# A change to a kernel

A Trainium2 kernel in Tile. Each change is traced through the code before it is run; then its result is given, and at the end why.

## The inputs

From the reference program:

~~~python
D_MODEL = 1024
BATCH = 1
SEQ = 2048
DEPTH = 2
DEC_BATCH = 1
DEC_SEQ = 512
PAST_LEN = 128
GLA_HEADS = 4
GLA_DK = 128
GLA_DV = 128
GLA_KW = GLA_HEADS * GLA_DK
GLA_WIDTH = GLA_HEADS * GLA_DV
GLA_RANK = 16
GLA_TAU = 16.0
GLA_CHUNK = 64
SWA_HEADS = 8
SWA_KV_HEADS = 2
SWA_GROUP = SWA_HEADS // SWA_KV_HEADS
SWA_HD = 64
SWA_WIDTH = SWA_HEADS * SWA_HD
SWA_KVW = SWA_KV_HEADS * SWA_HD
WINDOW = 128
BLOCK = 128
REL_BUCKETS = 32
REL_MAX_DIST = 128
CONV_WIDTH = D_MODEL
CONV_K = 3
DN_ALPHA = (2 * DEPTH) ** 0.25
DN_BETA = (8 * DEPTH) ** -0.25
LN_EPS = 1e-5
NORM_EPS = 1e-6
N_EVEN = (DEPTH + 1) // 2
N_ODD = DEPTH // 2
EVEN_SPLITS = (GLA_KW, GLA_KW, GLA_WIDTH, GLA_WIDTH, 2 * GLA_RANK, SWA_WIDTH, SWA_KVW, SWA_KVW, SWA_WIDTH)
EVEN_IN = sum(EVEN_SPLITS)
EVEN_MIX = GLA_WIDTH + SWA_WIDTH
ODD_IN = 4 * CONV_WIDTH
kernel_name = "hybrid_gla_swa_shortconv_encoder"
_drawn_inputs = setup_inputs
def setup_inputs(seed: int = 0) -> dict:
    key = jax.random.key(seed)
    ks = jax.random.split(key, 20)
    nrm = lambda k, shape, s: jax.random.normal(k, shape, jnp.float32) * s
    return {
        "x_prompt": nrm(ks[0], (BATCH, SEQ, D_MODEL), 1.0),
        "x_sample": nrm(ks[1], (DEC_BATCH, DEC_SEQ, D_MODEL), 1.0),
        "w_in_even": nrm(ks[2], (N_EVEN, D_MODEL, EVEN_IN), D_MODEL ** -0.5),
        "gla_w_up_fwd": nrm(ks[3], (N_EVEN, GLA_RANK, GLA_KW), GLA_RANK ** -0.5),
        "gla_b_fwd": nrm(ks[4], (N_EVEN, GLA_KW), 0.01),
        "gla_w_up_bwd": nrm(ks[5], (N_EVEN, GLA_RANK, GLA_KW), GLA_RANK ** -0.5),
        "gla_b_bwd": nrm(ks[6], (N_EVEN, GLA_KW), 0.01),
        "gla_norm_g": 1.0 + nrm(ks[7], (N_EVEN, GLA_DV), 0.01),
        "swa_sink": nrm(ks[8], (N_EVEN, SWA_HEADS), 0.5),
        "rel_bias": nrm(ks[9], (REL_BUCKETS, SWA_HEADS), 0.5),
        "w_out_even": nrm(ks[10], (N_EVEN, EVEN_MIX, D_MODEL), EVEN_MIX ** -0.5 * DN_BETA),
        "w_in_odd": nrm(ks[11], (N_ODD, D_MODEL, ODD_IN), D_MODEL ** -0.5),
        "conv_w": nrm(ks[12], (N_ODD, CONV_K, CONV_WIDTH), CONV_K ** -0.5),
        "w_out_odd": nrm(ks[13], (N_ODD, CONV_WIDTH, D_MODEL), CONV_WIDTH ** -0.5 * DN_BETA),
        "ln_g": 1.0 + nrm(ks[14], (DEPTH, D_MODEL), 0.01),
        "ln_b": nrm(ks[15], (DEPTH, D_MODEL), 0.01),
    }
def setup_inputs(seed=0):
    import zlib
    import numpy as np
    out = dict(_drawn_inputs(seed))
    spreads = {}
    factors = {'gla_w_up_fwd': 4.976,
     'gla_b_fwd': 26.457,
     'gla_w_up_bwd': 4.897,
     'gla_b_bwd': 24.829,
     'gla_norm_g': 27.114,
     'swa_sink': 64.0,
     'rel_bias': 7.166,
     'ln_g': 3.842,
     'ln_b': 3.696}
    for name, (base, spread) in spreads.items():
        noise = np.random.default_rng([zlib.crc32(name.encode()), seed]).standard_normal(out[name].shape)
        drawn = base * np.exp(spread * noise) if base else spread * noise
        out[name] = jnp.asarray(drawn.astype(out[name].dtype))
    for name, factor in factors.items():
        out[name] = (out[name] * factor).astype(out[name].dtype)
    return out
~~~

## The kernel

This version passes the check below.

~~~python
import math
import numpy as np
import concourse.bass as bass
import concourse.bacc as bacc
import concourse.tile as tile
from concourse import mybir
from concourse.bass_utils import run_bass_kernel_spmd
F32 = mybir.dt.float32
F32R = mybir.dt.float32r
I32 = mybir.dt.int32
AF = mybir.ActivationFunctionType
ALU = mybir.AluOpType
PSUM = bass.MemoryType.PSUM
D = 1024
SEQ = 2048
DSEQ = 512
T = SEQ + DSEQ
NG = T // 512
NC = T // 128
ALPHA = 4.0 ** 0.25
LN_EPS = 1e-5
NORM_EPS = 1e-6
NEG = -1e30
LEVELS = (1, 2, 4, 8)
def make_layout(i):
    f = np.float32
    a = {}
    x = np.concatenate([np.asarray(i["x_prompt"])[0], np.asarray(i["x_sample"])[0]], 0)
    a["x"] = x
    a["xT"] = np.ascontiguousarray(x.reshape(NG, 512, 2, 4, 128).transpose(0, 2, 4, 3, 1))
    w = np.asarray(i["w_in_even"])[0]
    qa, ka, va, za, gd, qb, kb, vb, zb = np.split(w, np.cumsum([512, 512, 512, 512, 32, 512, 128, 128]), axis=1)
    zbp = zb.reshape(D, 2, 4, 64).transpose(0, 2, 1, 3).reshape(D, 512)
    ch = np.concatenate([ka, qa, kb, qb, za, zbp], 1)
    a["w_ch"] = np.ascontiguousarray(ch.reshape(8, 128, 21, 128).transpose(2, 1, 0, 3))
    tk = np.concatenate([va, vb, gd], 1)
    a["w_tok"] = np.ascontiguousarray(tk.reshape(4, 2, 128, 2, 336).transpose(3, 0, 2, 1, 4))
    for nm, wu, b, o in (("up_b", "gla_w_up_bwd", "gla_b_bwd", 16), ("up_f", "gla_w_up_fwd", "gla_b_fwd", 0)):
        s = np.zeros((128, 512), f)
        for r in range(3):
            s[32 * r + o:32 * r + o + 16] = np.asarray(i[wu])[0]
        s[96] = np.asarray(i[b])[0]
        s[97] = np.asarray(i[b])[0]
        a[nm] = s
    wo = np.asarray(i["w_out_even"])[0]
    wob = wo[512:].reshape(2, 4, 64, D).transpose(1, 0, 2, 3).reshape(512, D)
    wo = np.concatenate([wo[:512], wob], 0)
    lay_out = lambda m: np.ascontiguousarray(m.reshape(4, 2, 128, 2, 512).transpose(3, 0, 2, 1, 4))
    a["w_oe"] = lay_out(wo)
    bg, cg, h, z = np.split(np.asarray(i["w_in_odd"])[0], 4, axis=1)
    od = np.stack([m.reshape(8, 128, 8, 128).transpose(2, 1, 0, 3) for m in (z, cg, h, bg)], 1)
    a["w_od"] = np.ascontiguousarray(od)
    a["w_oo"] = lay_out(np.asarray(i["w_out_odd"])[0])
    a["conv"] = np.ascontiguousarray(np.asarray(i["conv_w"])[0].reshape(3, 8, 128).transpose(2, 1, 0))
    a["norm_g"] = np.asarray(i["gla_norm_g"])[0].reshape(128, 1)
    a["sink"] = np.ascontiguousarray(np.broadcast_to(np.asarray(i["swa_sink"])[0], (128, 8)))
    a["relb"] = np.asarray(i["rel_bias"])
    a["ln_g"] = np.asarray(i["ln_g"])
    a["ln_b"] = np.asarray(i["ln_b"])
    a["ident"] = np.eye(128, dtype=f)
    m = np.zeros((128, 4, 32), np.int32)
    j = np.arange(128)[:, None] % 32
    ii = np.arange(32)[None, :]
    for n, s in enumerate(LEVELS):
        m[:, n] = (j // (2 * s) == ii // (2 * s)) & (j // s != ii // s)
    a["lmask"] = m
    r = np.arange(512) - 255
    n = np.abs(r)
    large = 8 + (np.log(np.maximum(n, 1) / 8) / np.log(128 / 8) * 8).astype(np.int32)
    bucket = (r > 0) * 16 + np.where(n < 8, n, np.minimum(large, 15))
    oh = np.zeros((32, 512), f)
    ok = n <= 128
    oh[bucket[ok], np.arange(512)[ok]] = 1.0
    a["onehot"] = oh
    a["mline"] = np.ascontiguousarray(np.broadcast_to(np.where(ok, 0.0, NEG).astype(f), (8, 512)))
    hl = np.zeros((128, 2), f)
    hl[:64, 0] = 1.0
    hl[96, 0] = 1.0
    hl[64:96, 1] = 1.0
    hl[97, 1] = 1.0
    a["hl"] = hl
    return a
def mk(t, off, dims):
    b = t[:]
    return bass.AP(b.tensor, b.offset + off, [list(b.ap[0])] + [list(d) for d in dims])
class Urgent:
    def __init__(self, tc, engine):
        self.tc, self.engine = tc, engine
    def __getattr__(self, name):
        f = getattr(self.engine, name)
        def call(*a, **k):
            with self.tc.high_priority(1000000):
                return f(*a, **k)
        return call
class Engines:
    def __init__(self, tc, nc, tensor):
        self.tensor = Urgent(tc, nc.tensor) if tensor else nc.tensor
        self.vector, self.scalar, self.gpsimd, self.sync = (
            Urgent(tc, e) for e in (nc.vector, nc.scalar, nc.gpsimd, nc.sync))
class Trunk:
    def __init__(self, tc, nc, I, y_out, ctx):
        self.tc, self.nc, self.I, self.y_out = tc, nc, I, y_out
        self.dense = Engines(tc, nc, False)
        self.first = Engines(tc, nc, True)
        P = lambda name, bufs, **k: ctx.enter_context(tc.tile_pool(name=name, bufs=bufs, **k))
        self.const = P("const", 1)
        self.stp = P("stp", 8)
        self.wp = P("wp", 2)
        self.yp = P("yp", 4)
        self.e2 = P("e2p", 1)
        self.md = P("mdp", 5)
        self.mg = P("mgp", 5)
        self.ms = P("msp", 3)
        self.small = P("small", 3)
        self.acc = P("acc", 4, space=PSUM)
        self.psg = P("psg", 2, space=PSUM)
        self.pss = P("pss", 2, space=PSUM)
        dr = lambda n, s: nc.dram_tensor(n, s, F32, kind="Internal").ap()
        self.q_s = dr("q_s", (NC, 128, 512))
        self.k_s = dr("k_s", (NC, 128, 512))
        self.d_s = dr("d_s", (NC, 128, 2, 512))
        self.v_s = dr("v_s", (NC, 128, 512))
        self.ga_s = dr("ga_s", (NC, 128, 512))
        self.gb_s = dr("gb_s", (NC, 128, 512))
        self.qb_s = dr("qb_s", (NC, 64, 8, 128))
        self.kb_s = dr("kb_s", (64, 2, T))
        self.vb_s = dr("vb_s", (NC, 128, 128))
        self.sb_s = dr("sb_s", (NC, 128, 512))
        self.line_s = dr("line_s", (8, 512))
        self.bias_s = dr("bias_s", (8, 128, 512))
        self.up = None
        self.mix_s = dr("mix_s", (NG, 2, 128, 4, 512))
        self.x1_s = dr("x1_s", (T, D))
        self.sf = {}
    def pd(self, shape=(128, 512), dt=F32):
        return self.acc.tile(list(shape), dt, tag="acc", name="acc")
    def pg(self, shape=(128, 512), dt=F32):
        return self.psg.tile(list(shape), dt, tag="psg", name="psg")
    def pw(self, shape=(128, 512), dt=F32):
        return self.pss.tile(list(shape), dt, tag="pss", name="pss")
    def m2(self, shape=(128, 512), dt=F32):
        return self.md.tile(list(shape), dt, tag="md", name="md")
    def mG(self, shape=(128, 512), dt=F32):
        return self.mg.tile(list(shape), dt, tag="mg", name="mg")
    def mS(self, shape=(128, 512), dt=F32):
        return self.ms.tile(list(shape), dt, tag="ms", name="ms")
    def sm(self, shape, tag, dt=F32):
        return self.small.tile(list(shape), dt, tag=tag, name=tag)
    def weight(self, src, n=1024):
        nc = self.dense
        raw = self.wp.tile([128, 1024], F32, tag="ws", name="ws", bufs=3)[:, :n]
        nc.sync.dma_start(raw, src)
        hi = self.wp.tile([128, 1024], F32R, tag="wh", name="wh")[:, :n]
        lo = self.wp.tile([128, 1024], F32R, tag="wl", name="wl")[:, :n]
        nc.scalar.copy(hi, raw)
        nc.gpsimd.tensor_tensor(lo, raw, hi.bitcast(F32), op=ALU.subtract)
        return hi, lo
    def split(self, src, hi, lo):
        nc = self.dense
        r = self.m2()
        nc.sync.dma_start(r[:], src)
        nc.scalar.copy(hi, r[:])
        nc.vector.tensor_tensor(lo, r[:], hi.bitcast(F32), op=ALU.subtract)
    def dense_ch(self, src, xh, xl):
        nc = self.dense
        wh, wl = self.weight(src.rearrange("p k c -> p (k c)"))
        p = self.acc.tile([128, 512], F32, tag="acc", name="acc")
        for k in range(8):
            c = slice(k * 128, k * 128 + 128)
            nc.tensor.matmul(p[:], wh[:, c], xh(k), start=(k == 0), stop=False)
            nc.tensor.matmul(p[:], wh[:, c], xl(k), start=False, stop=False)
        for k in range(8):
            c = slice(k * 128, k * 128 + 128)
            nc.tensor.matmul(p[:], wl[:, c], xh(k), start=False, stop=(k == 7))
        return p
    def dense_tok(self, src, n, tiles):
        nc = self.dense
        out = []
        for i, t in enumerate(tiles):
            out.append(self.acc.tile([128, 512], F32, tag="acc", name="acc")[:, :n] if i < 4 else self.pw()[:, :n])
        for kc in range(4):
            wh, wl = self.weight(src[kc].rearrange("p k c -> p (k c)"), 2 * n)
            ks = [(2 * kc + kk, slice(kk * n, kk * n + n)) for kk in range(2)]
            def high(xh, xl, p):
                for k, c in ks:
                    nc.tensor.matmul(p, xh(k), wh[:, c], start=(k == 0), stop=False)
                    nc.tensor.matmul(p, xl(k), wh[:, c], start=False, stop=False)
            def low(xh, p):
                for k, c in ks:
                    nc.tensor.matmul(p, xh(k), wl[:, c], start=False, stop=(k == 7))
            for (xh, xl), p in zip(tiles, out):
                high(xh, xl, p)
                if kc == 3:
                    low(xh, p)
            if kc < 3:
                for (xh, xl), p in zip(tiles, out):
                    low(xh, p)
        return out
    def log_sig(self, z, out):
        nc = self.dense
        nc.scalar.activation(out, z, AF.Abs)
        nc.scalar.activation(out, out, AF.Exp, scale=-1.0)
        nc.scalar.activation(out, out, AF.Ln, bias=1.0)
        nc.vector.scalar_tensor_tensor(out, z, 0.0, out, op0=ALU.min, op1=ALU.subtract)
    def silu(self, z, out, g=None):
        nc = self.dense
        self.log_sig(z, out)
        nc.scalar.activation(out, out, AF.Exp)
        if g is None:
            nc.vector.tensor_tensor(out, z, out, op=ALU.mult)
        else:
            nc.vector.scalar_tensor_tensor(out, z, g, out, op0=ALU.mult, op1=ALU.mult)
    def rstd(self, nc, out, var, scale, eps):
        nc.scalar.activation(out, var, AF.Ln, scale=scale, bias=eps)
        nc.scalar.activation(out, out, AF.Exp, scale=-0.5)
    def load(self, n, shape, dt=F32):
        t = self.const.tile(list(shape), dt, name=n)
        self.nc.sync.dma_start(t[:], self.I[n])
        return t
    def setup(self):
        nc, I, c = self.nc, self.I, self.const
        nc.scalar.preload_act_table_set("natural_log_exp_and_others")
        load = self.load
        self.ident = load("ident", (128, 128))
        self.hl = load("hl", (128, 2))
        self.norm_g = load("norm_g", (128, 1))
        self.eps = c.tile([128, 2], F32, name="eps")
        nc.vector.memset(self.eps[:, 0:1], LN_EPS)
        nc.vector.memset(self.eps[:, 1:2], NORM_EPS)
        self.one = c.tile([128, 1], F32, name="one")
        nc.vector.memset(self.one[:], 1.0)
    def setup_up(self):
        nc, I = self.dense, self.I
        self.up = []
        for n in ("up_b", "up_f"):
            raw = self.mG()
            nc.sync.dma_start(raw[:], I[n])
            hi = self.mG(dt=F32R)
            nc.scalar.copy(hi[:], raw[:])
            lo = self.mG()
            nc.vector.tensor_tensor(lo[:], raw[:], hi[:].bitcast(F32), op=ALU.subtract)
            nc.vector.tensor_scalar(lo[:], lo[:], self.hl[:, 1:2], None, op0=ALU.mult)
            st = self.e2.tile([128, 512], F32R, tag="ln" + n[-1], name="ln" + n[-1])
            nc.vector.scalar_tensor_tensor(st[:], hi[:].bitcast(F32), self.hl[:, 0:1], lo[:], op0=ALU.mult, op1=ALU.add)
            self.up.append(st)
    def setup_late(self):
        nc, I, c = self.nc, self.I, self.const
        load = self.load
        self.lmask = load("lmask", (128, 4, 32), I32)
        self.conv = load("conv", (128, 8, 3))
        self.sink = load("sink", (128, 8))
        self.nsink = c.tile([128, 8], F32, name="nsink")
        nc.vector.tensor_scalar(self.nsink[:], self.sink[:], -1.0, None, op0=ALU.mult)
        self.lmask16 = load("m16", (128, 32), I32)
    def setup_bias(self):
        nc, I, c = self.nc, self.I, self.const
        oh = self.mS((32, 512))
        nc.sync.dma_start(oh[:], I["onehot"])
        ml = self.mS((8, 512))
        nc.sync.dma_start(ml[:], I["mline"])
        rb = c.tile([32, 8], F32, name="relb")
        nc.sync.dma_start(rb[:], I["relb"])
        p = self.pw()
        nc.tensor.matmul(p[:8], rb[:], oh[:], start=True, stop=True)
        line = self.mS((8, 512))
        nc.vector.tensor_tensor(line[:], p[:8], ml[:], op=ALU.add)
        nc.sync.dma_start(self.line_s, line[:])
        for h in range(8):
            rows = self.mS()
            nc.sync.dma_start(rows[:], self.line_s[h:h + 1].broadcast_to([128, 512]))
            nc.sync.dma_start(self.bias_s[h], rows[:])
        self.bias = c.tile([128, 8, 384], F32, name="bias")
        b = self.bias_s
        nc.sync.dma_start(self.bias[:], bass.AP(b.tensor, b.offset + 127, [[511, 128], [65536, 8], [1, 384]]))
    def e1(self, g):
        nc, I = self.dense, self.I
        xh, xl = [], []
        for hf in range(2):
            lo = self.stp.tile([128, 4, 512], F32R, tag="st", name="st")
            hi = self.stp.tile([128, 4, 512], F32R, tag="st", name="st")
            for k in range(4):
                self.split(I["xT"][g, hf, :, k], hi[:, k], lo[:, k])
            xh.append(hi)
            xl.append(lo)
        fh = lambda k: xh[k // 4][:, k % 4]
        fl = lambda k: xl[k // 4][:, k % 4]
        cs = slice(4 * g, 4 * g + 4)
        tiles = [((lambda k, t=t: fh(k)[:, t * 128:t * 128 + 128]), (lambda k, t=t: fl(k)[:, t * 128:t * 128 + 128]))
                 for t in range(4)]
        p0 = self.dense_tok(I["w_tok"][0], 336, tiles)
        for t in range(4):
            v = self.m2()
            nc.scalar.copy(v[:, :336], p0[t])
            nc.sync.dma_start(self.v_s[4 * g + t, :, :336], v[:, :336])
        p1 = self.dense_tok(I["w_tok"][1], 336, tiles)
        rs = []
        for t in range(4):
            r = self.m2()
            nc.vector.tensor_copy(r[:, :336], p1[t])
            nc.sync.dma_start(self.v_s[4 * g + t, :, 336:], r[:, :176])
            nc.sync.dma_start(self.vb_s[4 * g + t], r[:, 176:304])
            rs.append(r)
        pg = self.pd()
        for t in range(4):
            nc.tensor.transpose(pg[:32, t * 128:t * 128 + 128], rs[t][:, 304:336], self.ident[:])
        if self.up is None:
            self.setup_up()
        G = self.m2(dt=F32R)
        nc.scalar.copy(G[0:32], pg[:32])
        nc.vector.tensor_tensor(G[32:64], pg[:32], G[0:32].bitcast(F32), op=ALU.subtract)
        nc.scalar.copy(G[64:96], pg[:32])
        nc.scalar.copy(G[96:128], self.one[96:128].broadcast_to([32, 512]))
        def decay(d, h):
            p = self.pd()
            nc.tensor.matmul(p[:], self.up[d][:, h * 128:h * 128 + 128], G[:], start=True, stop=True)
            o = self.m2()
            self.log_sig(p[:], o[:])
            nc.scalar.activation(o[:], o[:], AF.Exp, scale=1.0 / 16.0)
            nc.sync.dma_start(self.d_s[cs, :, d, h * 128:h * 128 + 128].rearrange("c p t -> p c t"),
                              o[:].rearrange("p (c t) -> p c t", c=4))
        def put(dst, h, o):
            nc.sync.dma_start(dst[cs, :, h * 128:h * 128 + 128].rearrange("c p t -> p c t"),
                              o[:].rearrange("p (c t) -> p c t", c=4))
        W = I["w_ch"]
        for u in range(21):
            p = self.dense_ch(W[u], fh, fl)
            if u < 4:
                o = self.m2()
                nc.scalar.copy(o[:], p[:])
                put(self.k_s, u, o)
                decay(0, u)
            elif u < 8:
                o = self.m2()
                nc.scalar.activation(o[:], p[:], AF.Copy, scale=128.0 ** -0.5)
                put(self.q_s, u - 4, o)
                decay(1, u - 4)
            elif u == 8:
                o = self.m2()
                nc.scalar.copy(o[:], p[:])
                for kv in range(2):
                    nc.sync.dma_start(self.kb_s[:, kv, g * 512:g * 512 + 512], o[64 * kv:64 * kv + 64])
            elif u < 13:
                o = self.m2()
                nc.scalar.activation(o[:], p[:], AF.Copy, scale=0.125)
                for hh in range(2):
                    nc.sync.dma_start(self.qb_s[cs, :, 2 * (u - 9) + hh].rearrange("c p t -> p c t"),
                                      o[64 * hh:64 * hh + 64].rearrange("p (c t) -> p c t", c=4))
            else:
                o = self.m2()
                self.silu(p[:], o[:], self.norm_g[:, 0:1] if u < 17 else None)
                put(self.ga_s if u < 17 else self.gb_s, (u - 13) % 4, o)
    def bwd(self, c, first, S):
        nc = self.first
        a = self.mG((128, 4, 128))
        nc.vector.memset(a[:, :, 0:1], 1.0)
        nc.sync.dma_start(a[:, :, 1:128], self.d_s[c, :, 0].rearrange("p (h t) -> p h t", h=4)[:, :, 0:127])
        last = self.sm((128, 4, 1), "alast")
        nc.sync.dma_start(last[:], self.d_s[c, :, 0].rearrange("p (h t) -> p h t", h=4)[:, :, 127:128])
        kt = self.mG((128, 4, 128))
        nc.sync.dma_start(kt[:].rearrange("p h t -> p (h t)"), self.k_s[c])
        v = self.mG()
        nc.sync.dma_start(v[:], self.v_s[c])
        for h in range(4):
            nc.vector.tensor_tensor_scan(a[:, h], a[:, h], self.one[:].broadcast_to([128, 128]), 1.0,
                                         op0=ALU.mult, op1=ALU.min)
        nc.vector.tensor_tensor(kt[:], kt[:], a[:], op=ALU.mult)
        nc.vector.tensor_tensor(last[:], last[:], a[:, :, 127:128], op=ALU.mult)
        pt = self.pg((128, 4, 128))
        for h in range(4):
            nc.tensor.transpose(pt[:, h], kt[:, h], self.ident[:])
        kk = self.mG((128, 4, 128))
        nc.scalar.copy(kk[:], pt[:])
        pv = self.pg((128, 4, 128))
        for h in range(4):
            nc.tensor.matmul(pv[:, h], kk[:, h], v[:, h * 128:h * 128 + 128], start=True, stop=True)
        Sn = self.e2.tile([128, 4, 128], F32, tag="S", name="S", bufs=2)
        if S is None:
            nc.scalar.copy(Sn[:], pv[:])
        else:
            for h in range(4):
                nc.vector.scalar_tensor_tensor(Sn[:, h], S[:, h], last[:, h], pv[:, h], op0=ALU.mult, op1=ALU.add)
        nc.sync.dma_start(self.sb_s[c - 1], Sn[:].rearrange("p h t -> p (h t)"))
        return Sn
    def gla(self, c, first, last):
        nc, e2 = self.nc, self.e2
        QK = e2.tile([128, 4, 512], F32, tag="QK", name="QK")
        T1 = e2.tile([128, 2, 512], F32, tag="tA", name="tA")
        T2 = e2.tile([128, 2, 256], F32, tag="tB", name="tB")
        q = self.mG()
        nc.sync.dma_start(q[:], self.q_s[c])
        nc.sync.dma_start(T1[:], self.d_s[c])
        nc.sync.dma_start(QK[:, 3], self.k_s[c])
        nc.sync.dma_start(QK[:, 2], self.k_s[c])
        v = self.mG()
        nc.sync.dma_start(v[:], self.v_s[c])
        nc.vector.tensor_tensor(QK[:, 0:2], q[:].unsqueeze(1).broadcast_to([128, 2, 512]), T1[:], op=ALU.mult)
        def blocks(out, lhs, rhs):
            for h in range(4):
                for p in range(4):
                    o = h * 128 + 32 * p
                    nc.tensor.matmul(out[32 * p:32 * p + 32, h], lhs(o), rhs(o), start=True, stop=True,
                                     tile_position=(0, 32 * p))
        acmp = self.sm((128, 4, 32), "acmp")
        pd = self.pg((128, 4, 32))
        blocks(pd, lambda o: mk(QK, 1536 + o, [[1, 32]]), lambda o: mk(q, o, [[1, 32]]))
        nc.vector.tensor_copy(acmp[:], pd[:])
        cur, nxt = T1, T2
        base = None
        for li, s in enumerate((1, 2, 4, 8, 16, 32, 64)):
            n = 512 // s
            nb = 256 // s
            if s <= 16:
                if s == 1:
                    km, ko = QK, 1536
                else:
                    km, ko = self.mG(), 0
                    kd = km[:].rearrange("p (b two s) -> p b two s", two=2, s=s)
                    nc.scalar.copy(kd[:, :, 0], mk(QK, 1536, [[2 * s, nb], [1, s]]))
                    nc.scalar.copy(kd[:, :, 1], mk(QK, 1024 + s, [[2 * s, nb], [1, s]]))
                lhs = lambda o: mk(km, ko + o, [[1, 32]])
                rhs = lambda o: mk(QK, o, [[2 * s, 16 // s], [512 + s, 2], [1, s]])
                if s < 16:
                    pl = self.pg((128, 4, 32))
                    blocks(pl, lhs, rhs)
                    nc.vector.copy_predicated(acmp[:], self.lmask[:, li].unsqueeze(1).broadcast_to([128, 4, 32]), pl[:])
                else:
                    base = self.pg((128, 4, 128))
                    for h in range(4):
                        for p in range(4):
                            o = h * 128 + 32 * p
                            nc.tensor.matmul(base[32 * p:32 * p + 32, h, 32 * p:32 * p + 32], lhs(o), rhs(o),
                                             start=True, stop=True, tile_position=(0, 32 * p))
            else:
                for h in range(4):
                    for b in range(64 // s):
                        lo, hi = 2 * s * b, 2 * s * b + s
                        nc.tensor.matmul(base[lo:lo + s, h, hi:hi + s], mk(QK, 1536 + h * 128 + lo, [[1, s]]),
                                         mk(QK, 512 + h * 128 + hi, [[1, s]]), start=True, stop=True,
                                         tile_position=(0, lo))
                        nc.tensor.matmul(base[hi:hi + s, h, lo:lo + s], mk(QK, 1024 + h * 128 + hi, [[1, s]]),
                                         mk(QK, h * 128 + lo, [[1, s]]), start=True, stop=True,
                                         tile_position=(0, hi))
            tot = lambda off, step: mk(cur, off, [[2, nb], [step, 2], [0, s]])
            if s < 64:
                kk = mk(QK, 1024 + s, [[2 * s, nb], [512 - s, 2], [1, s]])
                nc.vector.tensor_tensor(kk, kk, tot(0, n + 1), op=ALU.mult)
            elif not last:
                kk = mk(QK, 1536, [[128, 4], [1, 64]])
                nc.vector.tensor_tensor(kk, kk, mk(cur, n + 1, [[2, 4], [0, 64]]), op=ALU.mult)
            qq = mk(QK, 0, [[2 * s, nb], [512 + s, 2], [1, s]])
            nc.vector.tensor_tensor(qq, qq, tot(1, n - 1), op=ALU.mult)
            if s < 64 or not last:
                nc.vector.tensor_tensor(mk(nxt, 0, [[1, n]]), mk(cur, 0, [[2, n]]), mk(cur, 1, [[2, n]]), op=ALU.mult)
            cur, nxt = nxt, cur
        A = self.mG((128, 4, 128))
        nc.scalar.copy(A[:], base[:])
        for p in range(4):
            r = slice(32 * p, 32 * p + 32)
            m = self.lmask16[r].unsqueeze(1).broadcast_to([32, 4, 32])
            nc.vector.copy_predicated(A[r, :, r], m, acmp[r])
        Sb = None
        if not last:
            Sb = self.mG((128, 4, 128))
            nc.sync.dma_start(Sb[:].rearrange("p h t -> p (h t)"), self.sb_s[c])
        Sf = self.sf.get("s") if not first else None
        po = self.pg((128, 4, 128))
        for h in range(4):
            hs = slice(h * 128, h * 128 + 128)
            mm = [(A[:, h], v[:, hs])]
            if Sf is not None:
                mm.append((QK[:, 1, hs], Sf[:, h]))
            if Sb is not None:
                mm.append((QK[:, 0, hs], Sb[:, h]))
            for i, (l, r) in enumerate(mm):
                nc.tensor.matmul(po[:, h], l, r, start=(i == 0), stop=(i == len(mm) - 1))
        if not last:
            pt = self.pg((128, 4, 128))
            for h in range(4):
                nc.tensor.transpose(pt[:, h], QK[:, 3, h * 128:h * 128 + 128], self.ident[:])
            kt = self.mG((128, 4, 128))
            nc.scalar.copy(kt[:], pt[:])
            pv = self.pg((128, 4, 128))
            for h in range(4):
                nc.tensor.matmul(pv[:, h], kt[:, h], v[:, h * 128:h * 128 + 128], start=True, stop=True)
            Sn = e2.tile([128, 4, 128], F32, tag="S", name="S", bufs=2)
            if Sf is None:
                nc.scalar.copy(Sn[:], pv[:])
            else:
                for h in range(4):
                    nc.vector.scalar_tensor_tensor(Sn[:, h], Sf[:, h], mk(cur, 4 + h, [[1, 1]]), pv[:, h],
                                                   op0=ALU.mult, op1=ALU.add)
            self.sf["s"] = Sn
        ss = self.sm((128, 4), "ss")
        on = self.mG((128, 4, 128))
        for h in range(4):
            nc.scalar.activation(on[:, h], po[:, h], AF.Square, accum_out=ss[:, h:h + 1])
        self.rstd(nc, ss[:], ss[:], 1.0 / 128.0, self.eps[:, 1:2])
        for h in range(4):
            nc.scalar.activation(on[:, h], po[:, h], AF.Copy, scale=ss[:, h:h + 1])
        pt = self.pg((128, 4, 128))
        for h in range(4):
            nc.tensor.transpose(pt[:, h], on[:, h], self.ident[:])
        ga = self.mG((128, 4, 128))
        nc.sync.dma_start(ga[:].rearrange("p h t -> p (h t)"), self.ga_s[c])
        nc.vector.tensor_tensor(ga[:], pt[:], ga[:], op=ALU.mult)
        t = (c % 4) * 128
        nc.sync.dma_start(self.mix_s[c // 4, 0, :, :, t:t + 128], ga[:])
    def swa(self, c, first, last):
        nc, e2 = self.nc, self.e2
        k0, k1 = (1 if first else 0), (2 if last else 3)
        nk = k1 - k0
        a, b = k0 * 128, k1 * 128
        t0 = (c - 1 + k0) * 128
        w = nk * 128
        Pt = e2.tile([128, 8, 384], F32, tag="P", name="P")
        raw = mk(Pt, 0, [[128, 8], [1, 128]])
        for x in range(2):
            nc.sync.dma_start(raw[64 * x:64 * x + 64], self.qb_s[c])
        kr = mk(Pt, 1024, [[w, 2], [1, w]])
        for x in range(2):
            nc.sync.dma_start(kr[64 * x:64 * x + 64], self.kb_s[:, :, t0:t0 + w])
        Q = e2.tile([128, 8, 128], F32R, tag="Q", name="Q")
        nc.scalar.copy(Q[:], raw)
        nc.vector.tensor_tensor(Q[64:128], raw[64:128], Q[64:128].bitcast(F32), op=ALU.subtract)
        K = [e2.tile([128, 2, 384], F32R, tag="K%d" % x, name="K%d" % x) for x in range(2)]
        nc.scalar.copy(K[0][:, :, :w], kr)
        nc.vector.tensor_tensor(K[1][:, :, :w], kr, K[0][:, :, :w].bitcast(F32), op=ALU.subtract)
        V = e2.tile([128, 3, 128], F32, tag="V", name="V")
        nc.sync.dma_start(V[:, :nk], self.vb_s[c - 1 + k0:c - 1 + k1].rearrange("b p d -> p b d"))
        mx = self.sm((128, 8), "mx")
        for h in range(8):
            p = self.pw()
            nc.tensor.matmul(p[:, :w], Q[:, h], K[0][:, h // 4, :w], start=True, stop=False)
            nc.tensor.matmul(p[:, :w], Q[:, h], K[1][:, h // 4, :w], start=False, stop=True)
            nc.vector.tensor_tensor_reduce(out=Pt[:, h, :w], in0=p[:, :w], in1=self.bias[:, h, a:b], scale=1.0,
                                           scalar=NEG, op0=ALU.add, op1=ALU.max, accum_out=mx[:, h:h + 1])
        nm = self.sm((128, 8), "nm")
        nc.vector.scalar_tensor_tensor(nm[:], mx[:], -1.0, self.nsink[:], op0=ALU.mult, op1=ALU.min)
        es = self.sm((128, 8), "es")
        nc.vector.tensor_tensor(es[:], self.sink[:], nm[:], op=ALU.add)
        nc.scalar.activation(es[:], es[:], AF.Exp)
        den = self.sm((128, 8), "den")
        for h in range(8):
            nc.scalar.activation(Pt[:, h, :w], Pt[:, h, :w], AF.Exp, bias=nm[:, h:h + 1], accum_out=den[:, h:h + 1])
        nc.vector.tensor_tensor(den[:], den[:], es[:], op=ALU.add)
        nc.vector.reciprocal(den[:], den[:])
        for h in range(8):
            nc.vector.tensor_scalar(Pt[:, h, :w], Pt[:, h, :w], den[:, h:h + 1], None, op0=ALU.mult)
        po = self.pw((128, 4, 128))
        for kb in range(nk):
            PT = []
            for kv in range(2):
                pt = self.pw((128, 4, 128))
                for gq in range(4):
                    nc.tensor.transpose(pt[:, gq], Pt[:, 4 * kv + gq, kb * 128:kb * 128 + 128], self.ident[:])
                ptb = self.mS((128, 4, 128))
                if kv == 0:
                    nc.scalar.copy(ptb[:], pt[:])
                else:
                    nc.vector.tensor_copy(ptb[:], pt[:])
                PT.append(ptb)
            for kv in range(2):
                nc.tensor.matmul(po[64 * kv:64 * kv + 64], V[:, kb, 64 * kv:64 * kv + 64], PT[kv][:],
                                 start=(kb == 0), stop=(kb == nk - 1), tile_position=(0, 64 * kv))
        gb = self.mS((128, 4, 128))
        nc.sync.dma_start(gb[:].rearrange("p h t -> p (h t)"), self.gb_s[c])
        nc.vector.tensor_tensor(gb[:], po[:], gb[:], op=ALU.mult)
        t = (c % 4) * 128
        nc.sync.dma_start(self.mix_s[c // 4, 1, :, :, t:t + 128], gb[:])
    def seq(self, g):
        return (0, 16) if g < 4 else (16, 20)
    def e2_group(self, g):
        c0, c1 = self.seq(g)
        for c in range(4 * g, 4 * g + 4):
            self.gla(c, c == c0, c == c1 - 1)
            self.swa(c, c == c0, c == c1 - 1)
    def out_ln(self, W, tiles, rows, res, layer, dst, end=False):
        nc = self.dense
        g = self.e2.tile([128, D], F32, tag="lnf", name="lnf")
        b = self.e2.tile([128, D], F32, tag="lnb", name="lnb")
        nc.sync.dma_start(g[:], self.I["ln_g"][layer:layer + 1].broadcast_to([128, D]))
        nc.sync.dma_start(b[:], self.I["ln_b"][layer:layer + 1].broadcast_to([128, D]))
        ys = []
        for r in rows:
            y = self.yp.tile([128, D], F32, tag="y", name="y")
            nc.sync.dma_start(y[:], res[r * 128:r * 128 + 128])
            ys.append(y)
        def half(hf, y, p):
            c = slice(hf * 512, hf * 512 + 512)
            nc.vector.scalar_tensor_tensor(y[:, c], y[:, c], ALPHA, p, op0=ALU.mult, op1=ALU.add)
        def norm(y, r):
            st = self.sm((128, 2, 6), "bst")
            for hf in range(2):
                nc.vector.bn_stats(st[:, hf], y[:, hf * 512:hf * 512 + 512])
            mv = self.sm((128, 2), "mv")
            nc.vector.bn_aggr(mv[:], st[:].rearrange("p a b -> p (a b)"))
            self.rstd(nc, mv[:, 1:2], mv[:, 1:2], 1.0, self.eps[:, 0:1])
            nc.vector.scalar_tensor_tensor(y[:], y[:], mv[:, 0:1], g[:], op0=ALU.subtract, op1=ALU.mult)
            nc.vector.scalar_tensor_tensor(y[:], y[:], mv[:, 1:2], b[:], op0=ALU.mult, op1=ALU.add)
            nc.sync.dma_start(dst[r * 128:r * 128 + 128], y[:])
        for y, p in zip(ys, self.dense_tok(W[0], 512, tiles)):
            half(0, y, p)
        if not end:
            for y, p in zip(ys, self.dense_tok(W[1], 512, tiles)):
                half(1, y, p)
            for y, r in zip(ys, rows):
                norm(y, r)
            return
        wh = [self.stp.tile([128, 4, 512], F32R, tag="st", name="st") for _ in range(2)]
        wl = [self.stp.tile([128, 4, 512], F32R, tag="st", name="st") for _ in range(2)]
        for kc in range(4):
            raw = self.wp.tile([128, 2, 512], F32, tag="ws", name="ws", bufs=3)
            nc.sync.dma_start(raw[:], W[1, kc])
            hi, lo = (t[kc // 2][:, 2 * (kc % 2):2 * (kc % 2) + 2] for t in (wh, wl))
            nc.scalar.copy(hi, raw[:])
            nc.gpsimd.tensor_tensor(lo, raw[:], hi.bitcast(F32), op=ALU.subtract)
        for (xh, xl), y, r in zip(tiles, ys, rows):
            p = self.pd()
            for k in range(8):
                h, l = wh[k // 4][:, k % 4], wl[k // 4][:, k % 4]
                nc.tensor.matmul(p[:], xh(k), h, start=(k == 0), stop=False)
                nc.tensor.matmul(p[:], xh(k), l, start=False, stop=False)
                nc.tensor.matmul(p[:], xl(k), h, start=False, stop=(k == 7))
            half(1, y, p[:])
            norm(y, r)
    def out_even(self, g):
        nc = self.dense
        mh, ml = [], []
        for hf in range(2):
            hi = self.stp.tile([128, 4, 512], F32R, tag="st", name="st")
            lo = self.stp.tile([128, 4, 512], F32R, tag="st", name="st")
            for k in range(4):
                self.split(self.mix_s[g, hf, :, k], hi[:, k], lo[:, k])
            mh.append(hi)
            ml.append(lo)
        tiles = [((lambda k, t=t: mh[k // 4][:, k % 4, t * 128:t * 128 + 128]),
                  (lambda k, t=t: ml[k // 4][:, k % 4, t * 128:t * 128 + 128])) for t in range(4)]
        self.out_ln(self.I["w_oe"], tiles, range(4 * g, 4 * g + 4), self.I["x"], 0, self.x1_s)
    def odd(self, g):
        nc, I = self.dense, self.I
        c0, c1 = self.seq(g)
        first, last = 4 * g == c0, 4 * g + 4 == c1
        xh = [self.stp.tile([128, 4, 512], F32R, tag="st", name="st") for _ in range(2)]
        xl = [self.stp.tile([128, 4, 512], F32R, tag="st", name="st") for _ in range(2)]
        for hf in range(2):
            for t in range(4):
                r = (4 * g + t) * 128
                y = self.m2()
                nc.sync.dma_start(y[:], self.x1_s[r:r + 128, hf * 512:hf * 512 + 512])
                pt = (self.pg if 1 <= g <= 3 else self.pd)((128, 4, 128))
                for k in range(4):
                    self.first.tensor.transpose(pt[:, k], y[:, k * 128:k * 128 + 128], self.ident[:])
                o = xh[hf][:, :, t * 128:t * 128 + 128]
                nc.scalar.copy(o, pt[:])
                nc.vector.tensor_tensor(xl[hf][:, :, t * 128:t * 128 + 128], pt[:], o.bitcast(F32), op=ALU.subtract)
        fh = lambda k: xh[k // 4][:, k % 4]
        fl = lambda k: xl[k // 4][:, k % 4]
        mh = [self.stp.tile([128, 4, 512], F32R, tag="st", name="st") for _ in range(2)]
        ml = [self.stp.tile([128, 4, 512], F32R, tag="st", name="st") for _ in range(2)]
        if first:
            self.halo = None
        if not last:
            tl = self.sm((128, 8), "tlast")
            sl = self.sm((128, 8), "slast")
            cl = self.sm((128, 8), "clast")
        if not first:
            t0 = self.sm((128, 8), "tfirst")
        for ct in range(8):
            pz = self.dense_ch(I["w_od"][ct, 0], fh, fl)
            sz = self.m2()
            self.silu(pz[:], sz[:])
            pc = self.dense_ch(I["w_od"][ct, 1], fh, fl)
            ph = self.dense_ch(I["w_od"][ct, 2], fh, fl)
            tt = self.m2()
            nc.scalar.copy(tt[:], pc[:])
            nc.vector.tensor_tensor(tt[:], tt[:], ph[:], op=ALU.mult)
            cw = lambda i: self.conv[:, ct, i:i + 1]
            cv = self.m2()
            nc.scalar.activation(cv[:], tt[:], AF.Copy, scale=cw(1))
            nc.vector.scalar_tensor_tensor(cv[:, 1:], tt[:, :511], cw(0), cv[:, 1:], op0=ALU.mult, op1=ALU.add)
            nc.vector.scalar_tensor_tensor(cv[:, :511], tt[:, 1:], cw(2), cv[:, :511], op0=ALU.mult, op1=ALU.add)
            if not first:
                nc.vector.scalar_tensor_tensor(cv[:, 0:1], self.halo[0][:, ct:ct + 1], cw(0), cv[:, 0:1],
                                               op0=ALU.mult, op1=ALU.add)
                nc.vector.tensor_copy(t0[:, ct:ct + 1], tt[:, 0:1])
            pb = self.dense_ch(I["w_od"][ct, 3], fh, fl)
            nc.vector.tensor_tensor(sz[:], pb[:], sz[:], op=ALU.mult)
            if not last:
                nc.vector.tensor_copy(tl[:, ct:ct + 1], tt[:, 511:512])
                nc.vector.tensor_copy(sl[:, ct:ct + 1], sz[:, 511:512])
                nc.vector.tensor_copy(cl[:, ct:ct + 1], cv[:, 511:512])
            nc.vector.tensor_tensor(sz[:], sz[:], cv[:], op=ALU.mult)
            o = mh[ct // 4][:, ct % 4]
            nc.scalar.copy(o, sz[:])
            nc.vector.tensor_tensor(ml[ct // 4][:, ct % 4], sz[:], o.bitcast(F32), op=ALU.subtract)
        tiles = [((lambda k, t=t: mh[k // 4][:, k % 4, t * 128:t * 128 + 128]),
                  (lambda k, t=t: ml[k // 4][:, k % 4, t * 128:t * 128 + 128])) for t in range(4 if last else 3)]
        rows = list(range(4 * g, 4 * g + len(tiles)))
        if not first:
            ch, cl_ = self.carry
            _, hs, hc = self.halo
            nc.vector.tensor_tensor(t0[:], t0[:], self.conv[:, :, 2], op=ALU.mult)
            nc.vector.tensor_tensor(hc[:], hc[:], t0[:], op=ALU.add)
            nc.vector.tensor_tensor(hc[:], hc[:], hs[:], op=ALU.mult)
            nc.vector.tensor_copy(ch[:, :, 127], hc[:])
            nc.vector.tensor_tensor(cl_[:, :, 127], hc[:], ch[:, :, 127].bitcast(F32), op=ALU.subtract)
            tiles.insert(0, ((lambda k: ch[:, k]), (lambda k: cl_[:, k])))
            rows.insert(0, 4 * g - 1)
        self.out_ln(I["w_oo"], tiles, rows, self.x1_s, 1, self.y_out, g == 3)
        if not last:
            self.halo = (tl, sl, cl)
            self.carry = [self.e2.tile([128, 8, 128], F32R, tag="carry%d" % i, name="carry%d" % i) for i in range(2)]
            for dst, m in zip(self.carry, (mh, ml)):
                for hf in range(2):
                    nc.vector.tensor_copy(dst[:, 4 * hf:4 * hf + 4], m[hf][:, :, 384:512].bitcast(F32))
    def bwd_seq(self, g):
        c0, c1 = self.seq(g)
        for c in range(4 * g + 3, 4 * g - 1, -1):
            if c == c1 - 1:
                self.bst = None
            if c > c0:
                self.bst = self.bwd(c, c == c0, self.bst)
    def run(self):
        nc = self.nc
        self.setup()
        self.e1(4)
        self.setup_late()
        self.setup_bias()
        self.e1(3)
        self.bwd_seq(4)
        self.e2_group(4)
        self.e1(2)
        self.bwd_seq(3)
        self.e1(1)
        self.bwd_seq(2)
        self.out_even(4)
        self.e1(0)
        self.bwd_seq(1)
        self.bwd_seq(0)
        for g in range(4):
            self.e2_group(g)
        self.odd(4)
        self.out_even(0)
        for g in range(4):
            if g < 3:
                self.out_even(g + 1)
            self.odd(g)
def build(nc, arrays):
    from contextlib import ExitStack
    I = {n: nc.dram_tensor("in_" + n, a.shape, mybir.dt.from_np(a.dtype), kind="ExternalInput").ap()
         for n, a in arrays.items()}
    y = nc.dram_tensor("out_y", (T, D), F32, kind="ExternalOutput").ap()
    with tile.TileContext(nc) as tc:
        with ExitStack() as ctx:
            Trunk(tc, nc, I, y, ctx).run()
def kernel(**inputs):
    arrays = make_layout(inputs)
    j = np.arange(128)[:, None] % 32
    arrays["m16"] = (j // 16 == np.arange(32)[None, :] // 16).astype(np.int32)
    nc = bacc.Bacc("TRN2", target_bir_lowering=False, num_devices=1)
    build(nc, arrays)
    r = run_bass_kernel_spmd(nc, [{"in_" + n: a for n, a in arrays.items()}], core_ids=[0])
    y = r.results[0]["out_y"]
    return y[None, :SEQ], y[None, SEQ:]
~~~

## The check

Each version is built for the chip and then run in the instruction-level simulator with its race detector on. The run must end, and the outputs must be finite and agree with the reference within bounds. A version can fail by a data race, a semaphore race, a deadlock, NaN or inf, wrong values, a read of memory that it has not written, or a refusal by the build. The simulator fills memory that was never written with NaN and refuses most reads of bytes that still belong to an earlier tile. Tile gives a tile its slot at its first write; tiles of one tag take their slots in the order in which the code first writes them, while other ready work may be reordered; a deadlock over slots is found when the kernel is built.

## Change 1, to the kernel above

~~~diff
--- before.py
+++ after.py
@@ -109,7 +109,7 @@
         self.yp = P("yp", 4)
         self.e2 = P("e2p", 1)
         self.md = P("mdp", 5)
-        self.mg = P("mgp", 5)
+        self.mg = P("mgp", 4)
         self.ms = P("msp", 3)
         self.small = P("small", 3)
         self.acc = P("acc", 4, space=PSUM)
@@ -155,12 +155,15 @@
         nc.scalar.copy(hi, raw)
         nc.gpsimd.tensor_tensor(lo, raw, hi.bitcast(F32), op=ALU.subtract)
         return hi, lo
-    def split(self, src, hi, lo):
+    def split(self, src, hi, lo, pieces=1):
         nc = self.dense
-        r = self.m2()
-        nc.sync.dma_start(r[:], src)
-        nc.scalar.copy(hi, r[:])
-        nc.vector.tensor_tensor(lo, r[:], hi.bitcast(F32), op=ALU.subtract)
+        for k in range(0, 4, 2):
+            r = self.yp.tile([128, 2, 512], F32, tag="y", name="y")
+            for i in range(0, 2, 2 // pieces):
+                nc.sync.dma_start(r[:, i:i + 2 // pieces], src[:, k + i:k + i + 2 // pieces])
+            for i in range(2):
+                nc.scalar.copy(hi[:, k + i], r[:, i])
+                nc.vector.tensor_tensor(lo[:, k + i], r[:, i], hi[:, k + i].bitcast(F32), op=ALU.subtract)
     def dense_ch(self, src, xh, xl):
         nc = self.dense
         wh, wl = self.weight(src.rearrange("p k c -> p (k c)"))
@@ -278,8 +281,7 @@
         for hf in range(2):
             lo = self.stp.tile([128, 4, 512], F32R, tag="st", name="st")
             hi = self.stp.tile([128, 4, 512], F32R, tag="st", name="st")
-            for k in range(4):
-                self.split(I["xT"][g, hf, :, k], hi[:, k], lo[:, k])
+            self.split(I["xT"][g, hf], hi, lo, 2 if g == 4 else 1)
             xh.append(hi)
             xl.append(lo)
         fh = lambda k: xh[k // 4][:, k % 4]
@@ -368,7 +370,7 @@
         pt = self.pg((128, 4, 128))
         for h in range(4):
             nc.tensor.transpose(pt[:, h], kt[:, h], self.ident[:])
-        kk = self.mG((128, 4, 128))
+        kk = self.e2.tile([128, 4, 128], F32, tag="tB", name="tB")
         nc.scalar.copy(kk[:], pt[:])
         pv = self.pg((128, 4, 128))
         for h in range(4):
@@ -393,6 +395,10 @@
         nc.sync.dma_start(QK[:, 2], self.k_s[c])
         v = self.mG()
         nc.sync.dma_start(v[:], self.v_s[c])
+        Sb = None
+        if not last:
+            Sb = e2.tile([128, 4, 128], F32, tag="Sb", name="Sb")
+            nc.sync.dma_start(Sb[:].rearrange("p h t -> p (h t)"), self.sb_s[c])
         nc.vector.tensor_tensor(QK[:, 0:2], q[:].unsqueeze(1).broadcast_to([128, 2, 512]), T1[:], op=ALU.mult)
         def blocks(out, lhs, rhs):
             for h in range(4):
@@ -458,10 +464,6 @@
             r = slice(32 * p, 32 * p + 32)
             m = self.lmask16[r].unsqueeze(1).broadcast_to([32, 4, 32])
             nc.vector.copy_predicated(A[r, :, r], m, acmp[r])
-        Sb = None
-        if not last:
-            Sb = self.mG((128, 4, 128))
-            nc.sync.dma_start(Sb[:].rearrange("p h t -> p (h t)"), self.sb_s[c])
         Sf = self.sf.get("s") if not first else None
         po = self.pg((128, 4, 128))
         for h in range(4):
@@ -629,8 +631,7 @@
         for hf in range(2):
             hi = self.stp.tile([128, 4, 512], F32R, tag="st", name="st")
             lo = self.stp.tile([128, 4, 512], F32R, tag="st", name="st")
-            for k in range(4):
-                self.split(self.mix_s[g, hf, :, k], hi[:, k], lo[:, k])
+            self.split(self.mix_s[g, hf], hi, lo)
             mh.append(hi)
             ml.append(lo)
         tiles = [((lambda k, t=t: mh[k // 4][:, k % 4, t * 128:t * 128 + 128]),
@@ -734,6 +735,7 @@
         self.e1(1)
         self.bwd_seq(2)
         self.out_even(4)
+        self.up = None
         self.e1(0)
         self.bwd_seq(1)
         self.bwd_seq(0)
~~~

### Trace

**Step 1. The hunks in order.**
- `mgp` goes from 5 to 4 slots of 2 KiB.
- `split` takes a half group, stages it in `yp` tag `y` as `[128, 2, 512]`, and loops `k` over 0 and 2. `pieces` sets the DMAs per stage.
- `e1` calls `split` on `I["xT"][g, hf]`, with 2 pieces for g=4.
- In `bwd`, `kk` moves from tag `mg` to `e2` tag `tB`, one slot.
- In `gla`, `Sb` moves to a new `e2` tag `Sb`, one slot, loaded near the top. The old load goes.
- `out_even` calls the new `split` on `self.mix_s[g, hf]`.
- `run` sets `self.up = None` before `e1(0)`.

**Step 2. Indices of `split`.** `xT` is `(NG, 2, 128, 4, 512)` after the transpose, so `[g, hf]` gives `[128, 4, 512]`. `mix_s` is `(NG, 2, 128, 4, 512)`, the same. With pieces=1, `range(0, 2, 2)` gives i=0 and one DMA `r[:, 0:2] <- src[:, k:k+2]`. With pieces=2, i=0 and 1 give `r[:, 0:1] <- src[:, k:k+1]` and `r[:, 1:2] <- src[:, k+1:k+2]`. At k=0 blocks 0 and 1 arrive, at k=2 blocks 2 and 3. The copies write `hi[:, k + i]` from `r[:, i]`, so all four blocks of `hi` and `lo` are filled. Argument order: `e1` passes `hi, lo` though it creates `lo` first, and the signature is `(src, hi, lo, pieces)`. No swap. Each copy is `[128, 512]`, ScalarE then VectorE in SBUF, legal as before.

**Step 3. Space.** Stage tile: 2·512·4 = 4096 bytes, equal to `[128, D]`, so tag `y` does not grow. `mg` gives back 2048 bytes and `Sb` takes 4·128·4 = 2048. `tB` held `[128, 2, 256]` = 2048 bytes, and `kk` is 2048. The net change is zero bytes.

**Step 4. Can four `mg` slots starve `gla`?** Live in code order: `q`, `v` (2). At s=2 `km` makes 3; `q` has its last reads in the `QK[:, 0:2]` product and in the first `blocks`, so it is free soon. At s=4, 8, 16 a new `km` joins `v`, the former `km` being freed after its `blocks`. Then `A` and `v`; `kt` and `v`, with `A` at most beside them; `on`; `ga`. The peak is 3 or 4. In `bwd`: `a`, `kt`, `v` are 3. In `setup_up`: `raw`, `hi`, `lo` are 3, and the second round reuses freed slots. Four slots suffice when the code is followed in order, and first writes of a tag keep that order.

**Step 5. Tag `tB` shared by `kk` and `T2`.** `T2` gets its slot at s=1 through `mk(nxt, 0, [[1, n]])`. After seven swaps `cur` is `T2`, last read by `mk(cur, 4 + h, [[1, 1]])` for `Sn`. Then it is free. `bwd_seq(3)` after `e2_group(4)`: its `kk` waits for that release. Could `bwd` hold PSUM that `gla` needs for it? `pt` of `bwd` uses `psg`, whose earlier tiles in the code, `pv` of `gla` among them, are first written sooner. `gla` therefore never queues behind it. Consecutive `bwd` calls: `kk` is freed by the four matmuls into `pv`, before the next `kk`. No `bwd` call lies inside a `gla`, so `T2` and `kk` are never both needed at once.

**Step 6. `Sb` moved up.** It reads `sb_s[c]`. `bwd(c+1)` writes `sb_s[c - 1]` with its own c, that is this row. For group 4, c=16..18 are written by `bwd` of 17..19 in `bwd_seq(4)`, which precedes `e2_group(4)`. For the prompt, c=0..14 are written by `bwd` of 1..15, all traced before `for g in range(4)`. c=15 and c=19 are `last` and skip it. The load follows the store in code, so the DRAM dependency is tracked. Its one slot is freed by the `po` matmuls before the next `gla` needs it. The later `if Sb is not None` sees the same name.

**Step 7. Tags `lnb` and `lnf`, one slot each.** `setup_up` puts the decay weights in tags `"ln" + n[-1]`, the very tags of `out_ln`'s `g` and `b`. Before the change `out_even(4)` had to wait for `e1(0)`'s decays to free them. Now `e1(0)` stages through tag `y`. Would `out_even(4)` hold four `y` slots, wait for `g`, and leave `e1(0)` without a stage? With the old weights still used by `e1(0)` this would be a cycle. `self.up = None` breaks it: the first pair has its last reader in `e1(1)`, so `g` and `b` load after that, `norm` finishes, four `y` slots return, and `e1(0)` proceeds.

**Step 8. The rebuild in `e1(0)`.** `if self.up is None` calls `setup_up` before `decay`. The new `st` tiles wait for `out_even(4)`'s `norm`, traced earlier. `I["up_b"]`, `I["up_f"]` and `self.hl` are never altered, so the values match. The list starts empty, so `self.up[0]` is `up_b` again. The next user of the tags, `odd(4)`'s `out_ln`, comes after all decays of `e1(0)`.

**Step 9. Tag `y` elsewhere.** `out_even`: four stages (two per half) in turn, each freed once its `hi`/`lo` writes end, then four `ys`. The stages may wait for `st` slots held by an earlier `e1` or `odd`; those need only `y` tiles earlier in the order. `odd(3)` has 5 rows with 4 slots: `y4` waits for `y0`'s store. With `end` true, `y0` runs `half(1)` and `norm` on its own. The fifth product sits in `pss`, and the four `acc` slots are freed by `half(0)` of y0..y3, so `y0` can finish. No split comes after `odd(3)`, hence the new users do not touch this knot.

**Step 10. DMA completion and hazards.** With two pieces, i=0 and i=1 land in disjoint columns and each copy depends on its own bytes. The Trainium skill's DMA page says only a completion wait orders a reader after a DMA; all these accesses are on tracked tiles, so the waits are generated. Reuse of `y` between a store to `x1_s` and a new load is covered by the release, which depends on all accessors.

**Step 11. Weighing.** No fault was found. The riskiest new access is the staging of `e1(0)` in `y` behind `out_even(4)`, whose `g` and `b` share slots with the decay weights; `self.up = None` closes it. The forecast is a pass, with a slot deadlock as the leading alternative.

Verdict before the run: it passes the check (chance of passing: 88 in 100).

### Result

The version passed the check.

## Why change 1 passed

A near version deadlocked:

~~~text
DeadlockException: Deadlock detected!
Tile lnb_6510 (needed by I-6512, InstDMACopy from kernel.py::93) is waiting for a slot of tag 'lnb' (without tag= or offset=, a tile's tag is its name) of pool 'e2p' (bufs=1); all of that tag's slots are held by lnb_423.
Tile lnf_6509 (needed by I-6511, InstDMACopy from kernel.py::93) is waiting for a slot of tag 'lnf' (without tag= or offset=, a tile's tag is its name) of pool 'e2p' (bufs=1); all of that tag's slots are held by lnf_432.
[cut]
~~~

From that version to this one:

~~~diff
--- before.py
+++ after.py
@@ -736,4 +736,5 @@
         self.bwd_seq(2)
         self.out_even(4)
+        self.up = None
         self.e1(0)
         self.bwd_seq(1)
~~~

`out_ln` takes `g` and `b` from tags `lnf` and `lnb`, one slot each, and `setup_up` keeps the decay weights in the same tags. `run` calls `out_even(4)` before `e1(0)`. In the near version `self.up` is never cleared, so `decay` in `e1(0)` still reads the first pair. The message shows it: `lnb_6510` waits on `lnb_423`, and `lnf_6509` on `lnf_432`. The rest of the cycle is cut from the message and is likely this: `out_even(4)` fills the four `y` slots with residual rows, which only `norm` and its store release, and `norm` reads `g[:]` and `b[:]`. The changed `split` in `e1(0)` stages through tag `y`, so it waits for those rows, while the decays that would release the first pair wait for `e1(0)`'s split input.

`self.up = None` makes `e1(0)` call `setup_up` again. The first pair then has its last reader in `e1(1)`, so `g` and `b` load, `norm` runs, and the `y` slots return. The new pair waits only for `out_even(4)`, and its values are the same inputs. The original kernel needed no such line because `split` there staged through `self.m2()`, leaving `e1(0)` independent of `y`. The rule is the code's slot counts plus Tile's first-write order; the message confirms the `lnb`/`lnf` half.

On a chip. No chip run of this version is shown, and a pass in the simulator leaves that open.

The trace in hindsight. Step 7 decided it: it gave the whole cycle and the line that opens it, and step 8 checked the rebuilt weights. The near version's message confirms the held slots; its `y` half is likely, not printed.

Step 5 is false in one place: "last read by `mk(cur, 4 + h, [[1, 1]])` for `Sn`". That read exists only where `last` is false and `Sf` is set. Chunk 19, the one before `bwd_seq(3)`, is `last`; there `T2` is last read as `cur` at s=32. The slot is freed all the same, so the closure holds.

Step 10 guessed that each copy depends on its own bytes; nothing rests on it. The pass settles the `mg` count of four and the `tB` and `Sb` sharing for the simulated build.

To carry over. When staging moves to a pool tag that a later-stage routine also fills, trace whether that routine waits for a single-slot tile whose last reader sits behind the new staging, and check which line ends that tile's life before the routine.
